# A change to a kernel

A Trainium2 kernel in raw Bass. Each change is traced through the code before it is run; then its result is given, and at the end why.

## The inputs

From the reference program:

~~~python
D_MODEL = 2048
BATCH = 1
SEQ = 256
DEPTH = 1
N_HEADS_MLA = 8
Q_LORA = 512
KV_LORA = 256
MLA_NOPE = 128
MLA_ROPE = 64
MLA_V = 128
MLA_QK = MLA_NOPE + MLA_ROPE
DIL_GROUPS = ((128, 1), (512, 4), (2048, 16))
N_DIL_GROUPS = len(DIL_GROUPS)
N_HEADS_DIL = 8
DIL_HEAD = 128
DIL_ROT = DIL_HEAD // 4
ROPE_THETA = 500000.0
D_FF = 5632
PLE_DIM = 256
EPS = 1e-6
Q_BLOCK = 128
NEG = -1e30
OFF_CQ = 0
OFF_CKV = OFF_CQ + Q_LORA
OFF_KR = OFF_CKV + KV_LORA
OFF_DIL = OFF_KR + MLA_ROPE
DIL_QKV = N_DIL_GROUPS * 3 * N_HEADS_DIL * DIL_HEAD
OFF_GATE = OFF_DIL + DIL_QKV
N_BRANCH = 2
D_IN = OFF_GATE + N_BRANCH * D_MODEL
kernel_name = "hybrid_mla_dilated_gated_macaron"
_drawn_inputs = setup_inputs
def setup_inputs(seed: int = 0) -> dict:
    key = jax.random.key(seed)
    ks = jax.random.split(key, 32)
    f32 = jnp.float32
    def nrm(k, shape, fan):
        return jax.random.normal(k, shape, f32) * fan ** -0.5
    def gain(k, shape):
        return 1.0 + 0.1 * jax.random.normal(k, shape, f32)
    Dp = DEPTH
    return {
        "x": jax.random.normal(ks[0], (BATCH, SEQ, D_MODEL), f32),
        "p": jax.random.normal(ks[1], (DEPTH, BATCH, SEQ, PLE_DIM), f32),
        "positions": jnp.arange(SEQ, dtype=jnp.int32)[None, :]
        + jax.random.randint(ks[2], (BATCH, 1), 0, 4096, dtype=jnp.int32),
        "g_ffn1": gain(ks[3], (Dp, D_MODEL)),
        "w1_gate": nrm(ks[4], (Dp, D_MODEL, D_FF), D_MODEL),
        "w1_up": nrm(ks[5], (Dp, D_MODEL, D_FF), D_MODEL),
        "w1_down": nrm(ks[6], (Dp, D_FF, D_MODEL), D_FF),
        "g_mix": gain(ks[7], (Dp, D_MODEL)),
        "w_in": nrm(ks[8], (Dp, D_MODEL, D_IN), D_MODEL),
        "g_cq": gain(ks[9], (Dp, Q_LORA)),
        "w_uq": nrm(ks[10], (Dp, Q_LORA, N_HEADS_MLA * MLA_QK), Q_LORA),
        "g_ckv": gain(ks[11], (Dp, KV_LORA)),
        "w_ukv": nrm(ks[12], (Dp, KV_LORA, N_HEADS_MLA * (MLA_NOPE + MLA_V)), KV_LORA),
        "g_q_mla": gain(ks[13], (Dp, MLA_QK)),
        "g_k_mla": gain(ks[14], (Dp, MLA_QK)),
        "g_q_dil": gain(ks[15], (Dp, N_DIL_GROUPS, DIL_HEAD)),
        "g_k_dil": gain(ks[16], (Dp, N_DIL_GROUPS, DIL_HEAD)),
        "w_br_mla": nrm(ks[17], (Dp, N_HEADS_MLA * MLA_V, D_MODEL), N_HEADS_MLA * MLA_V),
        "w_br_dil": nrm(ks[18], (Dp, N_HEADS_DIL * DIL_HEAD, D_MODEL), N_HEADS_DIL * DIL_HEAD),
        "w_o": nrm(ks[19], (Dp, D_MODEL, D_MODEL), D_MODEL),
        "g_ffn2": gain(ks[20], (Dp, D_MODEL)),
        "w2_gate": nrm(ks[21], (Dp, D_MODEL, D_FF), D_MODEL),
        "w2_up": nrm(ks[22], (Dp, D_MODEL, D_FF), D_MODEL),
        "w2_down": nrm(ks[23], (Dp, D_FF, D_MODEL), D_FF),
        "g_ple": gain(ks[24], (Dp, D_MODEL)),
        "w_ple_gate": nrm(ks[25], (Dp, D_MODEL, D_MODEL), D_MODEL),
        "w_ple_proj": nrm(ks[26], (Dp, PLE_DIM, D_MODEL), PLE_DIM),
    }
def setup_inputs(seed=0):
    import zlib
    import numpy as np
    out = dict(_drawn_inputs(seed))
    spreads = {}
    factors = {'g_cq': 6.361,
     'g_ckv': 4.235,
     'g_q_mla': 6.081,
     'g_k_mla': 6.695,
     'g_q_dil': 6.84,
     'g_k_dil': 7.211,
     'g_ple': 37.093,
     'g_ffn2': 3.411}
    for name, (base, spread) in spreads.items():
        noise = np.random.default_rng([zlib.crc32(name.encode()), seed]).standard_normal(out[name].shape)
        drawn = base * np.exp(spread * noise) if base else spread * noise
        out[name] = __import__('jax').numpy.asarray(drawn.astype(out[name].dtype))
    for name, factor in factors.items():
        out[name] = (out[name] * factor).astype(out[name].dtype)
    return out
~~~

## The kernel

This version passes the check below. Parts that the changes do not touch are left out, as marked.

~~~python
from contextlib import ExitStack
import concourse.bass as bass
from concourse import mybir
ALU = mybir.AluOpType
ACT = mybir.ActivationFunctionType
AX_X = mybir.AxisListType.X
F32 = mybir.dt.float32
F32R = mybir.dt.float32r
BF16 = mybir.dt.bfloat16
I32 = mybir.dt.int32
ds = bass.ds
P = 128
BANK = 512
SLOTS = 4
UNIT = 1024
EPS = 1e-6
PRIMED = 1
# ... lines 18 to 24 left out
        self.eng, self.sem, self.n, self.past = eng, sem, 0, 0
# ... lines 26 to 34 left out
def hybrid_layer(nc, out, x, p, positions, g_ffn1, w1_gate, w1_up, w1_down, g_mix, w_in, g_cq, w_uq,
# ... lines 36 to 38 left out
    _, S, D = x.shape
    FF = w1_gate.shape[2]
    PLE = p.shape[3]
    LQ, LKV = g_cq.shape[1], g_ckv.shape[1]
    QK = g_q_mla.shape[1]
    GROUPS, HD = g_q_dil.shape[1:]
    NOPE = HD
    ROPE = QK - NOPE
    H = w_br_dil.shape[1] // HD
# ... lines 48 to 51 left out
    T, KD, KF = S // P, D // P, FF // P
# ... lines 53 to 55 left out
    NG = LQ // P + LKV // P
    FFN_TURNS, FFN_BODY = FF // BANK, 2 * KD // 2
    MERGE_TURNS, MERGE_BODY = D // BANK, 2 * (KD // 2 + H // 2)
# ... lines 59 to 62 left out
    (U_GU1, U_DOWN1, U_LAT, U_V0, U_UQ, U_UKV, U_V1, U_QK, U_V2, U_MERGE, U_WO, U_GU2, U_DOWN2, U_PLE) = starts
    UNITS = sum(counts)
    assert all(n % SLOTS == 0 for n in counts)
    with ExitStack() as ctx:
        def sem(name):
            return ctx.enter_context(nc.semaphore(name))
        def sb(name, shape, dt=F32):
            return ctx.enter_context(nc.sbuf_tensor(name, shape, dt))
        ps = ctx.enter_context(nc.psum_tensor("ps", [P, 8, BANK], F32))
        flat = ps[:, :, :].rearrange("p b c -> p (b c)")
        def banks(b, width):
            return flat[:, b * BANK:b * BANK + width]
# ... lines 75 to 82 stand in the diff
        ident = sb("ident", [P, P])
        ones, early = sb("ones", [P, P]), sb("early", [P, 1])
        inv_row = sb("inv_row", [P, S])
        gcol = sb("gcol", [P, 4 * KD + NG + 2])
        gq_mla, gk_mla = sb("gq_mla", [P, QK]), sb("gk_mla", [P, QK])
        gq_dil, gk_dil = sb("gq_dil", [P, GROUPS, HD]), sb("gk_dil", [P, GROUPS, HD])
        m_mla = sb("m_mla", [P, 2 * P], BF16)
        m_dil = sb("m_dil", [P, GROUPS, 2 * P], BF16)
        sin, cos = sb("sin", [P, T, NF]), sb("cos", [P, T, NF])
# ... lines 92 to 94 left out
        def at(name, where, shape, dt=F32):
            size = 4
            for n in shape[1:]:
                size *= n
            assert where + size <= room, (name, where, size, room)
            return nc.alloc_sbuf_tensor_at(name, shape, dt, offset=base + where)
        KB = 1024
        aTh, aTl = at("aTh", 0, [P, KF, S], F32R), at("aTl", 44 * KB, [P, KF, S], F32R)
        sg, gs = at("sg", 88 * KB, [P, 4, S]), at("gs", 92 * KB, [P, 4, S])
        junk = at("junk", 88 * KB, [P, UNIT])
        diag = at("diag", 98 * KB, [P, T, P])
        grow_1, grow_rest = at("grow_1", 16 * KB, [KD, P]), at("grow_rest", 17 * KB, [3 * KD + NG + 2, P])
        angle, turns, freq = (at(n, 96 * KB + 256 * j, [P, NF]) for j, n in enumerate(("angle", "turns", "freq")))
        pos_i, pos_f = at("pos_i", 96 * KB + 768, [P, T], I32), at("pos_f", 96 * KB + 800, [P, T])
        q_tok, kv_tok = at("q_tok", 0, [P, T, H * QK]), at("kv_tok", 16 * KB, [P, T, H * (NOPE + HD)])
        cTh, cTl = at("cTh", 32 * KB, [P, NG, S], F32R), at("cTl", 38 * KB, [P, NG, S], F32R)
        nT = at("nT", 32 * KB, [P, H, 2, S])
        rh = at("rh", 48 * KB, [P, T, 2, H, ROPE])
        rT = at("rT", 56 * KB, [P, 2, H // 2, S])
        sq = at("sq", 56 * KB, [P, H * QK])
        tmpA, tmpB = at("tmpA", 62 * KB, [P, H, ROPE // 2]), at("tmpB", 63 * KB, [P, H, ROPE // 2])
# ... lines 116 to 129 stand in the diff
        p_tok = at("p_tok", 16 * KB, [P, T, PLE])
        pTh, pTl = at("pTh", 18 * KB, [P, PLE // P, S], F32R), at("pTl", 20 * KB, [P, PLE // P, S], F32R)
        raw_in = [sem(f"raw_in{j}") for j in range(SLOTS)]
        hi_ready, lo_ready = sem("hi_ready"), sem("lo_ready")
        unit_done = sem("unit_done")
        x_in = [sem(f"x_in{j}") for j in range(4)]
        ident_in, row1_in, rows_in, consts_in, gains_in, p_in = (
            sem(n) for n in ("ident_in", "row1_in", "rows_in", "consts_in", "gains_in", "p_in"))
        ones_ready, gains_turned, gcol_ready, angles_ready, tables_ready = (
            sem(n) for n in ("ones_ready", "gains_turned", "gcol_ready", "angles_ready", "tables_ready"))
# ... lines 140 to 147 stand in the diff
        uq_tok, ukv_tok, uq_tok_1, ukv_tok_1 = (sem(n) for n in ("uq_tok", "ukv_tok", "uq_tok_1", "ukv_tok_1"))
        mla_sq, mla_var, mla_dev, mla_inv, mla_scaled, q_rotated, mla_ready, mla_turned, rT_q, rT_k, nT_even, nT_odd = (
            sem(n) for n in ("mla_sq", "mla_var", "mla_dev", "mla_inv", "mla_scaled", "q_rotated", "mla_ready",
                             "mla_turned", "rT_q", "rT_k", "nT_even", "nT_odd"))
        dil_tok, dil_sq, dil_ss, dil_var, dil_dev, dil_ready, dil_turned, dil_T, dil_v = (
            sem(n) for n in ("dil_tok", "dil_sq", "dil_ss", "dil_var", "dil_dev", "dil_ready", "dil_turned",
                             "dil_T", "dil_v"))
# ... lines 155 to 162 stand in the diff
        dve_step = sem("dve_step")
        ssq = small[:, 0:4]
        var, dev, inv, nwt = (small[:, 4 + 2 * j:6 + 2 * j] for j in range(4))
        css, cvar, cdev, cinv, cnwt = (small[:, 12 + 4 * j:16 + 4 * j] for j in range(5))
        mss, mvar, mdev, minv, mnwt = (small[:, 32 + 32 * j:64 + 32 * j] for j in range(5))
        dss, dvar, ddev, dinv, dnwt = (small[:, 32 + 32 * j:48 + 32 * j] for j in range(5))
# ... lines 169 to 171 left out
        PAIRS = [r * KD // 2 + (NG // 2 if r >= 2 else 0) for r in range(4)]
# ... lines 173 to 175 left out
        def _(sp):
            def wide(n, j, w, k, c0, width=UNIT):
                sp.wait_ge(lo_ready, n - (SLOTS - 1))
                sp.dma_start(raw[:, j % SLOTS, 0:width], w[0, k * P:(k + 1) * P, ds(c0, width)])\
                  .then_inc(raw_in[j % SLOTS], 16)
            def square(n, j, w, k, c0, waits=1):
                if waits and not (isinstance(n, int) and n < SLOTS):
                    sp.wait_ge(lo_ready, n + waits - SLOTS)
                sp.dma_start(raw[:, j % SLOTS, :].rearrange("p (k c) -> p k c", k=2),
                             w[0, k * P:(k + 2) * P, ds(c0, BANK)].rearrange("(k p) c -> p k c", p=P))\
                  .then_inc(raw_in[j % SLOTS], 16)
# ... lines 187 to 190 left out
            def load_gains():
                r0 = 0
                for g in (g_mix, g_ffn2, g_ple, g_cq, g_ckv, g_q_mla[:, 0:NOPE], g_k_mla[:, 0:NOPE]):
                    n = g.shape[1] // P
                    sp.dma_start(grow_rest[r0:r0 + n, :], g[0].rearrange("(k p) -> k p", p=P)).then_inc(rows_in, 16)
# ... lines 196 to 277 left out
            for n in range(T * UNIT // BANK):
                t, c0 = n // (UNIT // BANK), UNIT + n % (UNIT // BANK) * BANK
                sp.wait_ge(out_ready, n + 1)
                sp.dma_start(out[0, t * P:(t + 1) * P, c0:c0 + BANK], res[:, t, c0:c0 + BANK]).then_inc(out_done, 16)
            sp.wait_ge(out_done, 6 * 16)
        @block.gpsimd
        def _(pool):
            for s in (gs_ready, am_ready, a_ready, res_ready, dil_turned, dil_T, dil_ready, gi_ready):
                pool.sem_inc(s, PRIMED)
            pool.memset(ones[:, :], 1.0).then_inc(ones_ready, 1)
        @block.tensor
        def _(pe):
            def wide_tile(j, t, k, hi, lo, b0, width, K):
# ... lines 291 to 293 left out
                for a, w, first, last in ((xh, wh, k == 0, False), (xh, wl, False, False), (xl, wh, False, k == K - 1)):
                    for m, (c, e) in enumerate(cols):
                        mm = pe.matmul(ps[:, b0 + 2 * t + m, 0:e - c], a, w[:, s, c:e], start=first, stop=last)
                return mm
            def wide_unit(n, j, k, hi, lo, b0, width, K):
                pe.wait_ge(lo_ready, n + 1)
                for t in range(T):
                    mm = wide_tile(j, t, k, hi, lo, b0, width, K)
                mm.then_inc(unit_done, 1)
            def square_unit(n, j, k, hi, lo, b0, K):
                pe.wait_ge(lo_ready, n + 1)
                s = j % SLOTS
                for kk in range(2):
                    for c in range(4):
                        w0 = kk * BANK + c * P
                        o, end = ps[:, b0 + c // 2, (c % 2) * S:(c % 2 + 1) * S], k + kk == K - 1
                        pe.matmul(o, wh[:, s, w0:w0 + P], hi[:, k + kk, :], start=(k + kk == 0 and c % 2 == 0),
                                  stop=False, skip_group_check=True)
                        pe.matmul(o, wh[:, s, w0:w0 + P], lo[:, k + kk, :], start=False, stop=False,
                                  skip_group_check=True)
# ... lines 314 to 319 stand in the diff
                        for t in range(T):
                            mm = pe.transpose(ps[:, b0 + n, s * S + t * P:s * S + (t + 1) * P],
                                              src[:, t, (2 * p + s) * P:(2 * p + s + 1) * P], ident[:, :])
                    mm.then_inc(turned, 1)
            LEFT, RIGHT = range(KD // 4), range(KD // 4, KD // 2)
            def entry(r, j):
                if j == 0 and r:
                    pe.wait_ge(tr_lo, 2 * PAIRS[r] + KD // 2)
                if j == 2:
                    if r == 0:
                        pe.wait_ge(x_in[2], 16)
                        pe.wait_ge(x_in[3], 16)
                        pe.wait_ge(tr_lo, KD // 2)
                    else:
                        pe.wait_ge(res_ready, PRIMED + 4 * r)
                    turn(res, RIGHT, 4)
                if j == 6:
                    pe.wait_ge(diag_ready, r + 1)
                    pe.wait_ge(tr_lo, 2 * PAIRS[r] + KD // 2 + 2)
                    pe.wait_ge(ones_ready, 1)
                    pe.matmul(ps[:, 4, 0:S], ones[:, :], diag[:, :, :].rearrange("p t c -> p (t c)"),
                              start=True, stop=True).then_inc(row_turned, 1)
            def gate_up(u0, f):
# ... lines 343 to 364 stand in the diff
                    for k in range(K):
                        if half == 0 and k == K - 4:
                            pe.wait_ge(ready, PRIMED + after)
                        if half == 1 and k == 6:
                            pe.wait_ge(res_ready, PRIMED + 4 * (r - 1) + 2)
                            turn(res, LEFT, 0)
                        wide_unit(u0 + half * K + k, k, k, hi, lo, 4 * half, UNIT, K)
            def score(first, u, scores, bank):
# ... lines 373 to 375 left out
                for c, keys, parts in scores(h, t):
                    for m, (q, k) in enumerate(parts):
                        mm = pe.matmul(flat[:, bank * BANK + c:bank * BANK + c + keys], q, k,
                                       start=(m == 0), stop=(m == len(parts) - 1))
                mm.then_inc(score_done, 1)
            def attention(first, scores, values, n_keys, prob, pT, score_bank, turned_bank, out_bank, between):
                def output(u):
# ... lines 383 to 387 left out
                    for m in range(n):
                        mm = pe.matmul(ps[:, out_bank + u % 2, 0:P], values(h, t, m), pT[:, m * P:(m + 1) * P],
                                       start=(m == 0), stop=(m == n - 1))
                    mm.then_inc(pv_done, 1)
                for u, (h, t) in enumerate(items):
# ... lines 393 to 397 left out
                    for m in range(n_keys * (t + 1)):
                        mm = pe.transpose(flat[:, turned_bank * BANK + m * P:turned_bank * BANK + (m + 1) * P],
# ... lines 400 to 439 left out
            def turn_heads(heads):
                for h in heads:
# ... lines 442 to 444 left out
                    for t in range(T):
                        mm = pe.transpose(ps[:, b, S + t * P:S + (t + 1) * P], kv_tok[:, t, c0:c0 + NOPE], ident[:, :])
                    mm.then_inc(mla_turned, 1)
            def mla_scores(h, t):
                q0, r0 = t * P, (h % 2) * ROPE
                keys = (t + 1) * P
# ... lines 451 to 454 left out
            for k in range(KD):
                if k == 10:
# ... lines 457 to 459 left out
                    for a in range(2):
                        for h2 in range(H // 2):
                            for t in range(T):
                                c0 = (h2 % 2) * S + t * P
                                mm = pe.transpose(ps[:, 4 + 2 * a + h2 // 2, c0:c0 + P],
# ... lines 465 to 490 left out
            def qk_pass(s, a, u0, at_last=None):
                for k in range(KD):
                    if k == KD - 1 and at_last:
                        at_last()
                    if k == 11:
                        pe.wait_ge(dil_ready, PRIMED + 2 * s)
                        for h in range(H):
                            for t in range(T):
                                c0 = (4 - 4 * a) * BANK + h * S + t * P
                                mm = pe.transpose(flat[:, c0:c0 + P], tok[:, t, h * HD:(h + 1) * HD], ident[:, :])
                        mm.then_inc(dil_turned, 1)
                    wide_unit(u0 + k, k, k, hTh, hTl, 4 * a, UNIT, KD)
            pe.wait_ge(o_lo, len(items))
            with pe.Fori(0, GROUPS - 1) as g:
                pe.wait_ge(dil_T, PRIMED + 4 * g)
                qk_pass(2 * g + 1, 1, U_QK + KD + g * (2 * KD))
                pe.wait_ge(dil_T, PRIMED + 4 * g + 2)
                qk_pass(2 * g + 2, 0, U_QK + 2 * KD + g * (2 * KD))
            last = 2 * GROUPS - 1
            pe.wait_ge(dil_T, PRIMED + 2 * last - 2)
            qk_pass(last, 1, U_QK + last * KD)
            def dil_scores(h, t):
                keys = (t + 1) * P
                for g in range(GROUPS):
                    q0, k0 = h * S + t * P, h * S
                    yield g * keys, keys, [(qT[:, g, q0:q0 + P], kT[:, g, k0:k0 + keys])]
            def dil_values(h, t, m):
                g, tk = m // (t + 1), m % (t + 1)
                return vd[:, g, tk * UNIT + h * HD:tk * UNIT + (h + 1) * HD]
            def first_scores():
                pe.wait_ge(dil_T, PRIMED + 4 * GROUPS)
                score(len(items), 0, dil_scores, 4)
            pe.wait_ge(dil_T, PRIMED + 2 * last)
            qk_pass(last + 1, 0, U_V2, first_scores)
            def first_gates(u):
                if u == 0:
                    pe.wait_ge(dil_v, 6)
                if u == KD // 2:
                    pe.wait_ge(gate_out, 1)
                square_unit(U_MERGE + u, u, 2 * (u % (KD // 2)), hTh, hTl, 2, KD)
            attention(len(items), dil_scores, dil_values, GROUPS, prob_d, pT_d, 4, 6, 0, first_gates)
            j = KD
            pe.wait_ge(masked, 2 * len(items))
            pe.wait_ge(pT_ready, 2 * len(items))
            for part, (hi, lo) in enumerate(((omh, oml), (odh, odl))):
                if part:
                    pe.wait_ge(o_lo, 2 * len(items))
                for k in range(0, H, 2):
                    square_unit(U_MERGE + j, j, k, hi, lo, 4 + 2 * part, H)
# ... lines 540 to 555 stand in the diff
            gate_up(U_GU2, 1)
            down(U_DOWN2, aTh, aTl, KF, 3, a_ready, 2 * FFN_TURNS - 1, 2 * FFN_TURNS)
            j = 0
            for h in range(2):
                if h:
                    pe.wait_ge(psig_ready, 2)
                for k in range(KD):
                    if h == 0:
                        entry(3, k)
                        if k % 2 == 0:
                            pe.wait_ge(tr_lo, 2 * PAIRS[3] + k + 2)
                        if k == 10:
                            pe.wait_ge(p_in, 16)
                            pe.wait_ge(tr_lo, 2 * PAIRS[3] + KD)
                            for t in range(T):
                                for c in range(PLE // P):
                                    mm = pe.transpose(ps[:, 5, c * S + t * P:c * S + (t + 1) * P],
                                                      p_tok[:, t, c * P:(c + 1) * P], ident[:, :])
                            mm.then_inc(p_turned, 1)
# ... lines 575 to 585 left out
            pe.wait_ge(lo_ready, UNITS)
            for t in range(T):
                for k in range(PLE // P):
                    mm = wide_tile(j + k, t, k, pTh, pTl, 4, UNIT, PLE // P)
                mm.then_inc(last_done, 1)
        @block.scalar
        def _(act):
# ... lines 593 to 596 left out
            def split(n, j):
# ... lines 598 to 600 left out
                if not first:
                    act.wait_ge(unit_done, n - (SLOTS - 1))
                act.activation(wh[:, j % SLOTS, :], raw[:, j % SLOTS, :], ACT.Copy).then_inc(hi_ready, 1)
            def ahead(n, j):
                split(n + SLOTS, j)
            def root(src, dst, ready, count, done):
                act.wait_ge(ready, count)
                act.activation(dst, src, ACT.Sqrt).then_inc(done, 1)
            def high(dst, g0, before, pairs, b0):
                for n, p in enumerate(pairs):
                    act.wait_ge(turned, before + p + 1)
                    for s in range(2):
                        k = 2 * p + s
                        act.activation(dst[:, k, :], ps[:, b0 + n, s * S:(s + 1) * S], ACT.Copy,
                                       scale=gcol[:, g0 + k:g0 + k + 1]).then_inc(tr_hi, 1)
            LEFT, RIGHT = range(KD // 4), range(KD // 4, KD // 2)
            def squares(r, half):
                for t in range(T):
# ... lines 619 to 621 left out
                    else:
                        act.wait_ge(res_ready, PRIMED + 4 * (r - 1) + 2 * half + t + 1)
# ... lines 624 to 627 left out
                                   accum_out=ssq[:, c:c + 1]).then_inc(ss_ready, 1)
            def entry(r, j):
                if j == 0:
                    squares(r, 1)
                if j == 1:
                    high(hTh, r * KD, PAIRS[r], RIGHT, 4)
# ... lines 634 to 657 stand in the diff
                        ahead(u0 + half * K + k, k)
                        if half == 0 and meanwhile:
                            meanwhile(k)
                        if half == 1 and k == 5:
                            squares(r, 0)
                        if half == 1 and k in (6, 8, 10, 12):
                            high(hTh, r * KD, PAIRS[r], LEFT[k // 2 - 3:k // 2 - 2], k // 2 - 3)
            def v_tile(g, b0):
                act.wait_ge(unit_done, (U_V0, U_V1, U_V2)[g] + KD)
                act.activation(vd[:, g, 0:UNIT], banks(b0, UNIT), ACT.Copy, scale=inv[:, 0:1]).then_inc(dil_v, 1)
# ... lines 668 to 727 left out
            for t in range(T):
                for a, (c0, c1) in enumerate(((0, LQ), (LQ, LQ + LKV), (LQ + LKV, LAT))):
                    total = css[:, 2 * t + a:2 * t + a + 1] if a < 2 else kss_m[:, t:t + 1]
                    src = flat[:, 2 * t * BANK + c0:2 * t * BANK + c1]
# ... lines 732 to 750 left out
            for k in range(KD):
# ... lines 752 to 761 left out
                if k in (3, 4, 5, 6):
# ... lines 763 to 765 left out
                    for h in range(H):
                        c = (a * T + t) * H + h
                        src, step = ((q_tok, QK), (kv_tok, NOPE + HD))[a]
# ... lines 769 to 785 left out
            def evict(s, a):
                act.wait_ge(dil_turned, PRIMED + s)
                for t in range(T):
                    act.activation(tok[:, t, :], banks(4 * a + 2 * t, UNIT), ACT.Copy, scale=inv[:, t:t + 1])\
                       .then_inc(dil_tok, 1)
                act.wait_ge(dil_tok, 2 * s + 2)
                for t in range(T):
                    act.activation(banks(4 * a + 2 * t, UNIT), tok[:, t, :], ACT.Square).then_inc(dil_sq, 1)
            def follow(s, a, g, k):
                if k == 2:
                    root(dvar, ddev, dil_var, s + 1, dil_dev)
                if k == 11:
                    act.wait_ge(dil_turned, PRIMED + s + 1)
                    for e in range(2):
                        act.activation((qT, kT)[a][:, ds(g, 1), e * UNIT:(e + 1) * UNIT].rearrange("p a c -> p (a c)"),
                                       banks(4 * a + 2 * e, UNIT), ACT.Copy).then_inc(dil_T, 1)
            evict(0, 0)
            with act.Fori(0, GROUPS - 1) as g:
                for k in range(KD):
                    ahead(U_QK + KD + g * (2 * KD) + k, k)
                    follow(2 * g, 0, g, k)
                evict(2 * g + 1, 1)
                for k in range(KD):
                    ahead(U_QK + 2 * KD + g * (2 * KD) + k, k)
                    follow(2 * g + 1, 1, g, k)
                evict(2 * g + 2, 0)
            last = 2 * GROUPS - 1
# ... lines 813 to 824 left out
            def first_gates(u):
                ahead(U_MERGE + u, u)
                if u == KD // 2 - 1:
                    act.wait_ge(unit_done, U_MERGE + KD // 2)
                    act.activation(sg_first[:, :, :], quad(2), ACT.Copy).then_inc(gate_out, 1)
            attention(len(items), prob_d, pT_d, odh, GROUPS, SCALE_DIL, 6, 0, first_gates)
            def gate(n, dst):
                act.wait_ge(mgi_ready, n)
                act.activation(dst[:, :, :], dst[:, :, :], ACT.Sigmoid).then_inc(msig_ready, 1)
# ... lines 834 to 839 stand in the diff
                if j == KD:
                    gate(2, sg)
            merged(0)
            with act.Fori(1, MERGE_TURNS) as i:
                for j in range(MERGE_BODY):
# ... lines 845 to 851 stand in the diff
            gate_up(U_GU2, 1)
            down(U_DOWN2, KF, 3)
            act.wait_ge(unit_done, U_PLE)
            act.dma_start(p_tok[:, :, :], p[0, 0].rearrange("(t p) c -> p t c", p=P)).then_inc(p_in, 16)
            j = 0
            for h in range(2):
                for k in range(KD + PLE // P):
                    if U_PLE + j + SLOTS < UNITS:
# ... lines 860 to 862 left out
                    if h == 0 and k == 10:
                        act.wait_ge(p_turned, 1)
                        act.activation(pTh[:, :, :], ps[:, 5, :].rearrange("p (k s) -> p k s", s=S), ACT.Copy).then_inc(p_hi, 1)
                    if k == KD - 1:
                        act.wait_ge(unit_done, U_PLE + j + 1)
                        if h == 0:
                            act.wait_ge(inv_ready, 4)
                        for t in range(T):
                            if h:
                                act.wait_ge(res_ready, PRIMED + 12 + t + 1)
# ... lines 873 to 876 left out
        def _(dve):
            chain = Chain(dve, dve_step)
            def split(n, j):
                dve.wait_ge(hi_ready, n + 1)
                dve.tensor_tensor(wl[:, j % SLOTS, :], raw[:, j % SLOTS, :], wh[:, j % SLOTS, :].bitcast(F32),
                                  ALU.subtract).then_inc(lo_ready, 1)
# ... lines 883 to 890 left out
            def rest(dst, hi, g0, before, pairs, b0):
                for n, p in enumerate(pairs):
                    dve.wait_ge(tr_hi, 2 * (before + p) + 2)
                    for s in range(2):
                        k = 2 * p + s
                        dve.scalar_tensor_tensor(out=dst[:, k, :], in0=ps[:, b0 + n, s * S:(s + 1) * S],
                                                 scalar=gcol[:, g0 + k:g0 + k + 1], in1=hi[:, k, :].bitcast(F32),
                                                 op0=ALU.mult, op1=ALU.subtract).then_inc(tr_lo, 1)
            LEFT, RIGHT = range(KD // 4), range(KD // 4, KD // 2)
            def entry(r, j):
                if j == 1:
                    rest(hTl, hTh, r * KD, PAIRS[r], RIGHT, 4)
                if j == 2:
                    dve.wait_ge(ss_ready, 4 * r + 4)
                    chain(dve.tensor_tensor(var, ssq[:, 0:2], ssq[:, 2:4], ALU.add))
                    dve.tensor_scalar(var, var, 1.0 / D, EPS, ALU.mult, ALU.add).then_inc(var_ready, 1)
                    rsqrt(var, dev, inv, nwt, dev_ready, r + 1).then_inc(inv_ready, 1)
                    dve.wait_ge(inv_ready, r + 1)
                    for t in range(T):
                        ins = dve.tensor_scalar(diag[:, t, :], ident[:, :], inv[:, t:t + 1], None, ALU.mult)
                    ins.then_inc(diag_ready, 1)
                if j == 6:
                    dve.wait_ge(row_turned, r + 1)
                    dve.tensor_copy(inv_row[:, :], ps[:, 4, 0:S]).then_inc(row_ready, 1)
                    dve.wait_ge(row_ready, r + 1)
            rms4 = inv_row[:, :].unsqueeze(1).to_broadcast([P, 4, S])
            def gate_up(u0, f):
                def turn(i, j, n):
# ... lines 919 to 925 stand in the diff
                        dve.tensor_tensor(gs[:, :, :], gs[:, :, :], rms4, ALU.mult).then_inc(gs_ready, 1)
# ... lines 927 to 933 stand in the diff
                for j in range(FFN_BODY):
                    ahead(u0 + j, j)
                    entry(2 * f, j)
                    turn(0, j, u0 + j)
                with dve.Fori(1, FFN_TURNS) as i:
                    chain.enter(i - 1, 1)
                    for j in range(FFN_BODY):
                        ahead(u0 + i * FFN_BODY + j, j)
                        turn(i, j, u0 + i * FFN_BODY + j)
                    chain.leave(FFN_TURNS - 1)
            def down(u0, K, r, factor, meanwhile=None):
                for half in range(2):
                    for k in range(K):
                        if k == K - 1:
                            dve.wait_ge(unit_done, u0 + half * K + K)
                            for t in range(T):
                                part = res[:, t, half * UNIT:(half + 1) * UNIT]
                                dve.scalar_tensor_tensor(out=part, in0=banks(4 * half + 2 * t, UNIT), scalar=factor,
                                                         in1=part, op0=ALU.mult, op1=ALU.add).then_inc(res_ready, 1)
# ... lines 953 to 1169 left out
            def gate(n, b0, dst, units):
                dve.wait_ge(unit_done, units)
                dve.tensor_tensor(dst[:, :, :], quad(b0), rms4, ALU.mult).then_inc(mgi_ready, 1)
            attention(len(items), prob_d, dil_mask, odl, odh, GROUPS, SCALE_DIL, 4, 0,
                      lambda u: ahead(U_MERGE + u, u))
            dve.wait_ge(gate_out, 1)
            dve.tensor_tensor(sg_first[:, :, :], sg_first[:, :, :], rms4, ALU.mult).then_inc(mgi_ready, 1)
# ... lines 1177 to 1179 left out
            def product(n, b0, src, dst, units):
                dve.wait_ge(msig_ready, n)
                dve.wait_ge(unit_done, units)
                dve.tensor_tensor(dst[:, :, :], quad(b0), src[:, :, :], ALU.mult).then_inc(mprod_ready, 1)
            def merged(i):
                dve.wait_ge(mprod_ready, 2 * i + 2)
                dve.tensor_tensor(gs[:, :, :], gs[:, :, :], am[:, :, :], ALU.add).then_inc(m_sum, 1)
                dve.wait_ge(mh_ready, i + 1)
                dve.tensor_tensor(mTl[:, ds(i * 4, 4), :], gs[:, :, :],
                                  mTh[:, ds(i * 4, 4), :].bitcast(F32), ALU.subtract).then_inc(m_ready, 1)
            for j in range(KD, MERGE_BODY):
                ahead(U_MERGE + j, j)
                if j == KD + H // 2 - 1:
                    dve.wait_ge(pv_done, 2 * len(items))
                    product(1, 4, sg_first, gs, U_MERGE + j + 1)
                if j == MERGE_BODY - 1:
                    product(2, 6, sg, am, U_MERGE + j + 1)
            merged(0)
            with dve.Fori(1, MERGE_TURNS) as i:
# ... lines 1199 to 1211 stand in the diff
            down(U_DOWN2, KF, 3, 0.5)
            j = 0
            for h in range(2):
                for k in range(KD + PLE // P):
                    if U_PLE + j + SLOTS < UNITS:
                        ahead(U_PLE + j, j)
# ... lines 1218 to 1224 left out
                if h == 0:
                    dve.wait_ge(unit_done, U_PLE + j)
                    for t in range(T):
                        dve.wait_ge(psig_ready, t + 1)
                        part, dst = sgp[:, t, :], res[:, t, 0:UNIT]
                        dve.tensor_tensor(part, part, banks(4 + 2 * t, UNIT), ALU.mult).then_inc(psig_used, 1)
                        dve.wait_ge(psig_used, t + 1)
                        dve.tensor_tensor(dst, dst, part, ALU.add).then_inc(res_ready, 1)
            for t in range(T):
                dve.wait_ge(last_done, t + 1)
                dve.wait_ge(psig_ready, T + t + 1)
                for m in range(UNIT // BANK):
                    part = sgp[:, t, m * BANK:(m + 1) * BANK]
                    dst = res[:, t, UNIT + m * BANK:UNIT + (m + 1) * BANK]
                    dve.tensor_tensor(part, part, ps[:, 4 + 2 * t + m, :], ALU.mult).then_inc(last_used, 1)
                    dve.wait_ge(last_used, t * (UNIT // BANK) + m + 1)
                    dve.tensor_tensor(dst, dst, part, ALU.add).then_inc(out_ready, 1)
# ... lines 1242 to 1245 left out
    P, NEG, THETA = 128, -1e30, 500000.0
# ... lines 1247 to 1275 left out
~~~

## The check

Each version is built for the chip and then run in the instruction-level simulator with its race detector on. The run must end, and the outputs must be finite and agree with the reference within bounds. A version can fail by a data race, a semaphore race, a deadlock, NaN or inf, wrong values, a read of memory that it has not written, or a refusal by the build. The simulator fills memory that was never written with NaN and refuses most reads of bytes that still belong to an earlier tile.

## Change 1, to the kernel above

~~~diff
--- before.py
+++ after.py
@@ -75,8 +75,8 @@
         def quad(b):
             return banks(b, 4 * S).rearrange("p (c s) -> p c s", s=S)
         res = sb("res", [P, T, D])
-        hTh = sb("hTh", [P, KD, S], F32R)
-        hTl = sb("hTl", [P, KD, S], F32R)
+        hT = sb("hT", [P, KD, 2, S], F32R)
+        hTh, hTl = hT[:, :, 0, :], hT[:, :, 1, :]
         raw = sb("raw", [P, SLOTS, UNIT])
         wh = sb("wh", [P, SLOTS, UNIT], F32R)
         wl = sb("wl", [P, SLOTS, UNIT], F32R)
@@ -116,14 +116,17 @@
         k_rot = at("k_rot", 96 * KB, [P, T, ROPE])
         c_tok = at("c_tok", 88 * KB, [P, T, LAT])
         prob_m, pT_m = at("prob_m", 88 * KB, [P, 2, 2 * P]), at("pT_m", 90 * KB, [P, 2 * P])
-        omh, oml = at("omh", 0, [P, H, S], F32R), at("oml", 8 * KB, [P, H, S], F32R)
+        om = at("om", 0, [P, H, 2, S], F32R)
+        omh, oml = om[:, :, 0, :], om[:, :, 1, :]
         qT, kT = at("qT", 16 * KB, [P, GROUPS, H * S]), at("kT", 40 * KB, [P, GROUPS, H * S])
         vd = at("vd", 64 * KB, [P, GROUPS, T * UNIT])
         tok = at("tok", 88 * KB, [P, T, UNIT])
         ropeA, ropeB = (at(n, 96 * KB + 512 * j, [P, H, ROT // 2]) for j, n in enumerate(("ropeA", "ropeB")))
         prob_d, pT_d = at("prob_d", 88 * KB, [P, 2, 6 * P]), at("pT_d", 94 * KB, [P, 6 * P])
+        apart = at("apart", 97 * KB, [P, 4, S])
         sg_first = at("sg_first", 97 * KB, [P, 4, S])
-        odh, odl = at("odh", 16 * KB, [P, H, S], F32R), at("odl", 40 * KB, [P, H, S], F32R)
+        od = at("od", 16 * KB, [P, H, 2, S], F32R)
+        odh, odl = od[:, :, 0, :], od[:, :, 1, :]
         mTh, mTl = at("mTh", 48 * KB, [P, KD, S], F32R), at("mTl", 64 * KB, [P, KD, S], F32R)
         am = at("am", 80 * KB, [P, 4, S])
         sgp = at("sgp", 0, [P, T, UNIT])
@@ -140,8 +143,8 @@
         ss_ready, var_ready, dev_ready, inv_ready = (sem(n) for n in ("ss_ready", "var_ready", "dev_ready", "inv_ready"))
         diag_ready, row_turned, row_ready = (sem(n) for n in ("diag_ready", "row_turned", "row_ready"))
         turned, tr_hi, tr_lo = sem("turned"), sem("tr_hi"), sem("tr_lo")
-        gi_ready, sig_ready, gs_ready, am_ready, ah_ready, a_ready = (
-            sem(n) for n in ("gi_ready", "sig_ready", "gs_ready", "am_ready", "ah_ready", "a_ready"))
+        third_out, third_in, gi_ready, sig_ready, gs_ready, am_ready, ah_ready, a_ready = (
+            sem(n) for n in ("third_out", "third_in", "gi_ready", "sig_ready", "gs_ready", "am_ready", "ah_ready", "a_ready"))
         res_ready = sem("res_ready")
         lat_tok, lat_ss, lat_var, lat_dev, lat_ready = (
             sem(n) for n in ("lat_tok", "lat_ss", "lat_var", "lat_dev", "lat_ready"))
@@ -155,8 +158,8 @@
         score_done, masked, exp_done, prob_ready, prob_turned, pT_ready, pv_done, o_hi, o_lo = (
             sem(n) for n in ("score_done", "masked", "exp_done", "prob_ready", "prob_turned", "pT_ready",
                              "pv_done", "o_hi", "o_lo"))
-        gate_out, mgi_ready, msig_ready, mprod_ready, m_sum, mh_ready, m_ready = (
-            sem(n) for n in ("gate_out", "mgi_ready", "msig_ready", "mprod_ready", "m_sum", "mh_ready", "m_ready"))
+        gate_out, m_third_out, m_third_in, mgi_ready, msig_ready, mprod_ready, m_sum, mh_ready, m_ready = (
+            sem(n) for n in ("gate_out", "m_third_out", "m_third_in", "mgi_ready", "msig_ready", "mprod_ready", "m_sum", "mh_ready", "m_ready"))
         p_turned, p_hi, p_lo, psig_ready, psig_used, last_done, last_used, out_ready, out_done = (
             sem(n) for n in ("p_turned", "p_hi", "p_lo", "psig_ready", "psig_used", "last_done", "last_used",
                              "out_ready", "out_done"))
@@ -314,6 +317,18 @@
                         mm = pe.matmul(o, wl[:, s, w0:w0 + P], hi[:, k + kk, :], start=False, stop=end,
                                        skip_group_check=True)
                 mm.then_inc(unit_done, 1)
+            def paired_unit(n, j, k, parts, b0, K):
+                pe.wait_ge(lo_ready, n + 1)
+                s = j % SLOTS
+                for kk in range(2):
+                    both = parts[:, k + kk, :, :].rearrange("p a s -> p (a s)")
+                    for c in range(4):
+                        w0, end = kk * BANK + c * P, k + kk == K - 1
+                        pe.matmul(ps[:, b0 + c, :], wh[:, s, w0:w0 + P], both, start=(k + kk == 0), stop=end,
+                                  skip_group_check=True)
+                        mm = pe.matmul(ps[:, b0 + c, 0:S], wl[:, s, w0:w0 + P], both[:, 0:S], start=False, stop=end,
+                                       skip_group_check=True)
+                mm.then_inc(unit_done, 1)
             def turn(src, pairs, b0):
                 for n, p in enumerate(pairs):
                     for s in range(2):
@@ -343,22 +358,23 @@
                 r = 2 * f
                 for j in range(KD // 2):
                     entry(r, j)
-                    if f == 0 and j == 4:
+                    pe.wait_ge(tr_lo, 2 * PAIRS[r] + 2 * j + 2)
+                    if f == 0 and j == KD // 2 - 1:
                         pe.wait_ge(rows_in, 16 * 7)
                         n = 3 * KD + NG + 2
-                        pe.transpose(ps[:, 3, 0:n], grow_rest[:, :], ident[0:n, 0:n]).then_inc(gains_turned, 1)
-                    pe.wait_ge(tr_lo, 2 * PAIRS[r] + 2 * j + 2)
-                    square_unit(u0 + j, j, 2 * j, hTh, hTl, 0, KD)
+                        pe.transpose(ps[:, 7, 0:n], grow_rest[:, :], ident[0:n, 0:n]).then_inc(gains_turned, 1)
+                    paired_unit(u0 + j, j, 2 * j, hT, 0, KD)
                 pe.wait_ge(row_ready, r + 1)
+                pe.wait_ge(gcol_ready, 2)
                 for j in range(KD // 2):
-                    square_unit(u0 + KD // 2 + j, j, 2 * j, hTh, hTl, 4, KD)
+                    paired_unit(u0 + KD // 2 + j, j, 2 * j, hT, 4, KD)
                 with pe.Fori(1, FFN_TURNS) as i:
                     pe.wait_ge(gi_ready, PRIMED + f * FFN_TURNS + i)
                     for j in range(KD // 2):
-                        square_unit(u0 + i * FFN_BODY + j, j, 2 * j, hTh, hTl, 0, KD)
+                        paired_unit(u0 + i * FFN_BODY + j, j, 2 * j, hT, 0, KD)
                     pe.wait_ge(am_ready, PRIMED + f * FFN_TURNS + i)
                     for j in range(KD // 2):
-                        square_unit(u0 + i * FFN_BODY + KD // 2 + j, j, 2 * j, hTh, hTl, 4, KD)
+                        paired_unit(u0 + i * FFN_BODY + KD // 2 + j, j, 2 * j, hT, 4, KD)
             def down(u0, hi, lo, K, r, ready, before, after):
                 pe.wait_ge(ready, PRIMED + before)
                 for half in range(2):
@@ -540,16 +556,13 @@
                     j += 1
             with pe.Fori(1, MERGE_TURNS) as i:
                 j = 0
-                for part, (hi, lo, K, b0) in enumerate(((hTh, hTl, KD, 2), (omh, oml, H, 4),
-                                                        (hTh, hTl, KD, 0), (odh, odl, H, 6))):
-                    if part == 0:
-                        pe.wait_ge(mgi_ready, 2 * i)
-                    if part == 1:
-                        pe.wait_ge(mprod_ready, 2 * i - 1)
-                    if part == 3:
-                        pe.wait_ge(mprod_ready, 2 * i)
+                for part, (src, K) in enumerate(((hT, KD), (om, H), (hT, KD), (od, H))):
+                    if part % 2 == 0:
+                        pe.wait_ge(mgi_ready, 2 * i + part // 2)
+                    else:
+                        pe.wait_ge(mprod_ready, 2 * i + part // 2)
                     for k in range(0, K, 2):
-                        square_unit(U_MERGE + i * MERGE_BODY + j, j, k, hi, lo, b0, K)
+                        paired_unit(U_MERGE + i * MERGE_BODY + j, j, k, src, 4 * (part % 2), K)
                         j += 1
             pe.wait_ge(mgi_ready, 2 * MERGE_TURNS)
             down(U_WO, mTh, mTl, KD, 2, m_ready, MERGE_TURNS - 1 - PRIMED, MERGE_TURNS - PRIMED)
@@ -634,24 +647,31 @@
                 if j == 2:
                     root(var, dev, var_ready, r + 1, dev_ready)
             def gate_up(u0, f):
-                def turn(i, j):
+                def third(b0, n):
+                    act.wait_ge(unit_done, n)
+                    act.activation(sg[:, :, :], ps[:, b0:b0 + 4, S:2 * S], ACT.Copy).then_inc(third_out, 1)
+                def turn(i, j, n):
                     if j == KD // 2 - 1:
+                        act.wait_ge(am_ready, PRIMED + f * FFN_TURNS + i)
+                        third(0, n + 1)
                         act.wait_ge(gi_ready, PRIMED + f * FFN_TURNS + i + 1)
                         act.activation(sg[:, :, :], gs[:, :, :], ACT.Sigmoid).then_inc(sig_ready, 1)
                     if j == FFN_BODY - 1:
+                        act.wait_ge(gs_ready, PRIMED + f * FFN_TURNS + i + 1)
+                        third(4, n + 1)
                         act.wait_ge(am_ready, PRIMED + f * FFN_TURNS + i + 1)
                         act.activation(aTh[:, ds(i * 4, 4), :], gs[:, :, :], ACT.Copy).then_inc(ah_ready, 1)
                 for j in range(FFN_BODY):
                     ahead(u0 + j, j)
                     entry(2 * f, j)
-                    if f == 0 and j == 4:
+                    if f == 0 and j == KD // 2 - 2:
                         act.wait_ge(gains_turned, 2)
-                        act.activation(gcol[:, KD:], ps[:, 3, 0:3 * KD + NG + 2], ACT.Copy).then_inc(gcol_ready, 1)
-                    turn(0, j)
+                        act.activation(gcol[:, KD:], ps[:, 7, 0:3 * KD + NG + 2], ACT.Copy).then_inc(gcol_ready, 1)
+                    turn(0, j, u0 + j)
                 with act.Fori(1, FFN_TURNS) as i:
                     for j in range(FFN_BODY):
                         ahead(u0 + i * FFN_BODY + j, j)
-                        turn(i, j)
+                        turn(i, j, u0 + i * FFN_BODY + j)
             def down(u0, K, r, meanwhile=None):
                 for half in range(2):
                     for k in range(K):
@@ -834,6 +854,10 @@
             def merged(i):
                 act.wait_ge(m_sum, i + 1)
                 act.activation(mTh[:, ds(i * 4, 4), :], gs[:, :, :], ACT.Copy).then_inc(mh_ready, 1)
+            def third(b0, units, products):
+                act.wait_ge(unit_done, units)
+                act.wait_ge(mprod_ready, products)
+                act.activation(apart[:, :, :], ps[:, b0:b0 + 4, S:2 * S], ACT.Copy).then_inc(m_third_out, 1)
             gate(1, sg_first)
             for j in range(KD, MERGE_BODY):
                 ahead(U_MERGE + j, j)
@@ -845,7 +869,10 @@
                     ahead(U_MERGE + i * MERGE_BODY + j, j)
                     for a in range(2):
                         if j == a * (MERGE_BODY // 2) + KD // 2 - 1:
+                            third(0, U_MERGE + i * MERGE_BODY + j + 1, 2 * i + a)
                             gate(2 * i + a + 1, sg)
+                        if j == (a + 1) * (MERGE_BODY // 2) - 1:
+                            third(4, U_MERGE + i * MERGE_BODY + j + 1, 2 * i + a)
                     if j == MERGE_BODY - 1:
                         merged(i)
             down(U_WO, KD, 2)
@@ -919,7 +946,10 @@
                     if j == KD // 2 - 1:
                         dve.wait_ge(unit_done, n + 1)
                         dve.wait_ge(a_ready, PRIMED + f * FFN_TURNS + i)
-                        dve.tensor_tensor(gs[:, :, :], quad(0), rms4, ALU.mult).then_inc(gi_ready, 1)
+                        dve.wait_ge(third_out, 2 * (f * FFN_TURNS + i) + 1)
+                        dve.tensor_tensor(gs[:, :, :], ps[:, 0:4, 0:S], sg[:, :, :], ALU.add).then_inc(third_in, 1)
+                        dve.wait_ge(third_in, 2 * (f * FFN_TURNS + i) + 1)
+                        dve.tensor_tensor(gs[:, :, :], gs[:, :, :], rms4, ALU.mult).then_inc(gi_ready, 1)
                     if j == KD // 2:
                         dve.wait_ge(sig_ready, f * FFN_TURNS + i + 1)
                         chain(dve.tensor_tensor(gs[:, :, :], gs[:, :, :], sg[:, :, :], ALU.mult))
@@ -927,7 +957,10 @@
                     if j == FFN_BODY - 1:
                         dve.wait_ge(unit_done, n + 1)
                         dve.wait_ge(gs_ready, PRIMED + f * FFN_TURNS + i + 1)
-                        dve.tensor_tensor(gs[:, :, :], quad(4), gs[:, :, :], ALU.mult).then_inc(am_ready, 1)
+                        dve.wait_ge(third_out, 2 * (f * FFN_TURNS + i) + 2)
+                        dve.tensor_tensor(sg[:, :, :], ps[:, 4:8, 0:S], sg[:, :, :], ALU.add).then_inc(third_in, 1)
+                        dve.wait_ge(third_in, 2 * (f * FFN_TURNS + i) + 2)
+                        dve.tensor_tensor(gs[:, :, :], sg[:, :, :], gs[:, :, :], ALU.mult).then_inc(am_ready, 1)
                         dve.wait_ge(ah_ready, f * FFN_TURNS + i + 1)
                         dve.tensor_tensor(aTl[:, ds(i * 4, 4), :], gs[:, :, :],
                                           aTh[:, ds(i * 4, 4), :].bitcast(F32), ALU.subtract).then_inc(a_ready, 1)
@@ -1199,13 +1232,25 @@
                 for j in range(MERGE_BODY):
                     ahead(U_MERGE + i * MERGE_BODY + j, j)
                     for a in range(2):
+                        n = 4 * (i - 1) + 2 * a
                         if j == a * (MERGE_BODY // 2) + KD // 2 - 1:
                             dve.wait_ge(mprod_ready, 2 * i + a)
-                            gate(2 * i + a + 1, (2, 0)[a], sg, U_MERGE + i * MERGE_BODY + j + 1)
+                            dve.wait_ge(m_third_out, n + 1)
+                            dve.tensor_tensor(sg[:, :, :], ps[:, 0:4, 0:S], apart[:, :, :], ALU.add)\
+                               .then_inc(m_third_in, 1)
+                            dve.wait_ge(m_third_in, n + 1)
+                            dve.tensor_tensor(sg[:, :, :], sg[:, :, :], rms4, ALU.mult).then_inc(mgi_ready, 1)
                         if j == (a + 1) * (MERGE_BODY // 2) - 1:
                             if a == 0:
                                 dve.wait_ge(m_ready, i)
-                            product(2 * i + a + 1, (4, 6)[a], sg, (gs, am)[a], U_MERGE + i * MERGE_BODY + j + 1)
+                            dve.wait_ge(msig_ready, 2 * i + a + 1)
+                            dve.wait_ge(m_third_out, n + 2)
+                            dst = (gs, am)[a]
+                            dve.tensor_tensor(dst[:, :, :], ps[:, 4:8, 0:S], apart[:, :, :], ALU.add)\
+                               .then_inc(m_third_in, 1)
+                            dve.wait_ge(m_third_in, n + 2)
+                            dve.tensor_tensor(dst[:, :, :], dst[:, :, :], sg[:, :, :], ALU.mult)\
+                               .then_inc(mprod_ready, 1)
                 merged(i)
             down(U_WO, KD, 2, 1.0)
             gate_up(U_GU2, 1)
~~~

### Trace

1. Hunks, in order.
 - hTh/hTl become views of `hT` [P,KD,2,S].
 - omh/oml become views of `om` at 0. `apart` is added at 97 KB. odh/odl become views of `od` at 16 KB; the old odl stood at 40 KB.
 - New semaphores are third_out, third_in, m_third_out and m_third_in.
 - `paired_unit` takes four banks from b0, with a 512-wide moving operand.
 - PE gate_up uses banks 0-3 and 4-7; the gains transpose moves to bank 7 at j = 7, with a gcol_ready wait.
 - The PE merge loop alternates b0 = 0 and 4, with new wait counts.
 - ACT gets `third`, in gate_up and in merge; the gcol copy moves to j = 6.
 - DVE gets a two-step add then multiply, in gate_up and in merge.

2. Is `paired_unit` legal and equal in value? S = 256, so `both` is 512 fp32 wide and the output `ps[:, b0 + c, :]` is exactly one 2 KiB bank. `start=(k + kk == 0)` falls once per bank, on the full-width matmul, before the wl matmul into columns 0:S. Columns 0:S hold wh·hi + wl·hi and columns S:2S hold wh·lo. Their sum is the old three-term result.

3. FFN handoff, turn i = 0, f = 0. `third(0, n + 1)` needs am_ready >= 1, met by the PRIMED increment. It copies the right halves into sg, third_out = 1. DVE waits for 1, adds into gs, third_in = 1, then multiplies by rms4, gi_ready = 2. ACT waits gi_ready >= 2 before the sigmoid overwrites sg. `third(4, ...)` waits gs_ready >= 2, which follows the DVE read of sg. DVE waits third_out >= 2 and ends with am_ready = 2.
 Turn 1: third(0) waits am_ready >= 2, after the last read of sg. Turn 10, the last (5632/512 = 11 turns): counts 21 and 22; f = 1 begins at 23. The counts join up.

4. Does PE overwrite banks 0-3 too soon? For i >= 1 it waits `gi_ready, PRIMED + f*FFN_TURNS + i`, after both the copy and the add of turn i-1. Banks 4-7 wait for am_ready likewise. On f = 1, LEFT transposes stand in banks 0-3, but `entry` at j = 0 waits `2 * PAIRS[r] + KD // 2`, all four pairs. For r = 0 the bank of the first LEFT transposes lies in omitted lines. The wait `tr_lo, KD // 2` before RIGHT goes to bank 4 hints at banks 4-7, but does not settle it.

5. Gains in bank 7: at j = 7 PE has waited tr_lo >= 16, so all eight pairs, bank 7 included, are consumed. ACT waits gains_turned at j = 6, after its split of unit 10, which needs only seven finished units. PE needs lo_ready >= 8 for unit 7, and that unit's split was issued earlier. No cycle. `pe.wait_ge(gcol_ready, 2)` protects bank 7 before the up units.

6. Merge turns, i = 1. Part 0 waits mgi_ready >= 2; part 1 waits mprod_ready >= 2; parts 2 and 3 wait 3 and 3. ACT `third(0, ..., 2)` waits mprod_ready >= 2, DVE answers m_third_in = 1 and mgi_ready = 3, ACT gates, then `third(4, ..., 2)` gives m_third_out = 2. DVE writes gs only after `m_ready, i`. For a = 1 the counts are 3 and 4. At i = 3 they end at 12. `apart` shares bytes with sg_first, whose last read is product 1, so mprod_ready >= 2 covers it.

7. Bytes of om: 8·2·256·4 = 16 KB, 0-16 KB, the old union, over q_tok (2 x 6 KB). Old head 2 reached q_tok heads 5 and 6 in t = 1; new head 2, at 4-6 KB, reaches heads 5 to 7 in t = 0. When `turn_heads` runs is omitted, so this stays unresolved.

8. Bytes of od: also 16 KB, now 16-32 KB. qT stands at 16-40 KB, group g at 16 + 8g KB, head h 1 KB further per head. kT stands at 40-64 KB. The old odh[h] at 16 KB + h·1 KB covered qT group 0 of the same head, and odl[h] covered kT group 0 of the same head. The new od[h] starts at 16 KB + h·2 KB. Is that still only dead data?
 - Head 0: hi on group-0 q of head 0, lo on group-0 q of head 1.
 - Head 1: hi on head 2, lo on head 3.
 - Head 2: heads 4 and 5. Head 3: heads 6 and 7.
 - Heads 4-7: group 1, heads 0-7.
 `dil_scores` reads `qT[:, g, q0:q0 + P]` with q0 = h * S + t * P for all three groups, head by head, inside the attention loop. Nothing copies qT elsewhere first.

9. Can the late writes all follow the reads? The score area is one buffer (`score_bank` has no u % 2), and the outputs alternate over `out_bank + u % 2`, so outputs are drained as the loop runs. With heads ascending, head 3 is items 6 and 7 while head 7 is items 14 and 15. Item 6's lo half lands on head 7's q eight items before it is read; a two-bank output area cannot defer that drain so long. The item order is in omitted lines; with heads descending, head 7 would overwrite group-1 q of head 6 and head 4 that of heads 0 and 1, so values still break.

10. Is it a race or just a wrong value? The nearest pair is item 0's lo against item 2's score. If score u + 1 precedes output u - 1 on PE, pv_done orders that read before the write. For distant pairs, score waits on softmax progress and DVE's in-order queue would put the od write before the read. That makes the overwrite ordered and finite: q of another head is replaced by attention output. The waits in `score` and `attention` are omitted, so an unordered near pair remains possible.

11. Weighing: the FFN and merge handoffs close. The od layout destroys queries of heads still to be read on every plausible order, with finite data of ordinary size. Wrong values are forecast first; a data race at the nearest pair is the main alternative.

Verdict before the run: it gives wrong values (chance of passing: 4 in 100).

### Result

The version failed with a data race.

~~~text
RaceCondition: Single-core race (core 0)
WRITE(od_87) without proper synchronization with prior op READ(qT_77) which is PE instruction #6418, but this WRITE is only synchronized with PE instructions through #6393.
Prior Instruction I-6290 :  PE Matmult wait:S[masked]>=22 out=[dt.float32@ps_set+2048:[[4096, 128], [1, 128]]] in=[dt.float32@kT_78_set+768:[[6144, 128], [1, 128]], dt.float32@qT_77_set+768:[[6144, 128], [1, 128]]] start_tensor_calc=True stop_tensor_calc=True tile_size=(128, 128) tile_position=(0, 0) 
Current Instruction I-14136 : DVE TensorTensor wait:S[o_hi]>=19 out=[dt.float32r@od_87_set+768:[[4096, 128], [1, 128]]] in=[dt.float32@ps_set:[[4096, 128], [1, 128]], dt.float32@od_87_set+512:[[4096, 128], [1, 128]]] op=AluOpType.subtract  update:S[o_lo]++1
~~~

## Trying a fix

Steps 8 and 10 found it. DVE writes `od` from element 768: head 1's lo half, t = 0. PE #6418 reads `qT` at 768: head 3's group-0 query. The pairs need room where each head covers only dead bytes, such as its own dead q and k; all of 16-64 KB is occupied.

~~~diff
--- before.py
+++ after.py
@@ -119,5 +119,5 @@
         om = at("om", 0, [P, H, 2, S], F32R)
         omh, oml = om[:, :, 0, :], om[:, :, 1, :]
-        qT, kT = at("qT", 16 * KB, [P, GROUPS, H * S]), at("kT", 40 * KB, [P, GROUPS, H * S])
+        qk = at("qk", 16 * KB, [P, GROUPS * H, 2, S])
         vd = at("vd", 64 * KB, [P, GROUPS, T * UNIT])
         tok = at("tok", 88 * KB, [P, T, UNIT])
@@ -529,6 +529,5 @@
                 keys = (t + 1) * P
                 for g in range(GROUPS):
-                    q0, k0 = h * S + t * P, h * S
-                    yield g * keys, keys, [(qT[:, g, q0:q0 + P], kT[:, g, k0:k0 + keys])]
+                    yield g * keys, keys, [(qk[:, g * H + h, 0, t * P:(t + 1) * P], qk[:, g * H + h, 1, 0:keys])]
             def dil_values(h, t, m):
                 g, tk = m // (t + 1), m % (t + 1)
@@ -818,6 +817,5 @@
                     act.wait_ge(dil_turned, PRIMED + s + 1)
                     for e in range(2):
-                        act.activation((qT, kT)[a][:, ds(g, 1), e * UNIT:(e + 1) * UNIT].rearrange("p a c -> p (a c)"),
-                                       banks(4 * a + 2 * e, UNIT), ACT.Copy).then_inc(dil_T, 1)
+                        act.activation(qk[:, ds(g * H + 4 * e, 4), a, :], quad(4 * a + 2 * e), ACT.Copy).then_inc(dil_T, 1)
             evict(0, 0)
             with act.Fori(0, GROUPS - 1) as g:
~~~

`qk` fills the same 48 KB, 16-64 KB, and its group 0 has the strides of `od`: hi lands on the same head's q and lo on its k, as in the passing kernel. The paired matmul keeps its contiguous operand. New risks are a left-out use of `qT` or `kT`, the register offset `g * H + 4 * e`, and a fault in the merge turns that the first one hid. The traced counts close, so a pass is likely. Chance of passing: 82 in 100.

The patched version passed the check.

The run confirms the merged layout and its offset `g * H + 4 * e`; no chip ran the patched version. It cures the fault: each `od` half lands on its own head's group-0 bytes. No wait is added and the paired 512-wide matmul stays. "its own dead q and k" guesses at the left-out order: the t = 0 lo half covers keys that the t = 1 score also reads. Of the two steps credited before the patch, only step 8 found the fault: step 10 did not reach the reported pair.

## Why change 1 failed

The rule, from the message: a write must be synchronized with the earlier read of its bytes. Before the change, the separate `odh` and `odl` met only the same head's q and k, whose scores likely came before the output that DVE waits for. A chip could be harmed: the Trainium skill's architecture overview calls unsynchronized concurrent access a real hazard, and wherever the write comes first an unread query is overwritten.

The trace in hindsight. Step 8 found the faulty layout, and step 11 kept a race as the alternative, but at the nearest pair. Step 10 leaned to the wrong result, and step 11 and the verdict followed it. Step 10 said "score waits on softmax progress and DVE's in-order queue would put the od write before the read", without a printed wait to show it.

An in-order queue orders only the issue of DVE's own instructions. PE is ordered only behind those that precede the increment it awaits. The printed tail waits `pe.wait_ge(masked, 2 * len(items))` and `pe.wait_ge(o_lo, 2 * len(items))` separately, so masking progress is not output progress.

Step 10 also tested the nearest pair, two items apart. The message names items 2 and 6, four apart. Step 8's map gives distances of 2, 4, 6 and 8 items ahead; only the ends were worked out, and the pairs between were left to the general claim about distant pairs.

The wrong values of step 9, item 6 over head 7's q for item 14, were not seen in a run; the patched version has no such overlap. Step 7's doubt over `om` is answered only by a simulator pass with that layout kept.

To carry over. When a buffer's layout changes over memory that a pipelined loop still reads, map each write to the item that reads those bytes and name the wait, or the chain of waits, that puts the read before the write, at every distance; an in-order queue on one engine does not by itself order another engine's reads.
